# A change to a kernel

A Trainium2 kernel in Tile for eight cores. Each change is traced through the code before it is run; then its result is given, and at the end why.

## The inputs

From the reference program:

~~~python
D_MODEL = 1024
BATCH = 1
SEQ = 2048
DEPTH = 1
CHUNK = 64
Q_BLOCK = 128
EPS = 1e-6
FOX_HEADS = 8
FOX_HD = 64
FOX_W = FOX_HEADS * FOX_HD
MLA_HEADS = 8
MLA_NOPE = 64
MLA_ROPE = 32
MLA_V = 64
Q_LORA = 256
KV_LORA = 128
ROPE_THETA = 10000.0
MLA_W = MLA_HEADS * MLA_V
MIX_W = FOX_W + MLA_W
IN_SIZES = (FOX_W, FOX_W, FOX_W, FOX_HEADS, Q_LORA, KV_LORA, MLA_ROPE)
IN_COLS = int(sum(IN_SIZES))
IN_SPLITS = [int(s) for s in np.cumsum(IN_SIZES)[:-1]]
D_FF = 4 * D_MODEL
kernel_name = "hymba_fox_mla_sqrelu_block"
_drawn_inputs = setup_float32
def setup_float32(seed: int = 0) -> dict:
    key = jax.random.key(0)
    ks = jax.random.split(key, 16)
    L = DEPTH
    def w(k, shape, fan_in):
        return jax.random.normal(k, shape, jnp.float32) * fan_in ** -0.5
    def gain(k, shape):
        return 1.0 + 0.05 * jax.random.normal(k, shape, jnp.float32)
    return {
        "x": jax.random.normal(ks[0], (BATCH, SEQ, D_MODEL), jnp.float32),
        "g_mix": gain(ks[1], (L, D_MODEL)),
        "w_in": w(ks[2], (L, D_MODEL, IN_COLS), D_MODEL),
        "b_f": 3.0 + 0.5 * jax.random.normal(ks[3], (L, FOX_HEADS), jnp.float32),
        "g_q": gain(ks[4], (L, Q_LORA)),
        "w_q_up": w(ks[5], (L, Q_LORA, MLA_HEADS * (MLA_NOPE + MLA_ROPE)), Q_LORA),
        "g_kv": gain(ks[6], (L, KV_LORA)),
        "w_kv_up": w(ks[7], (L, KV_LORA, MLA_HEADS * (MLA_NOPE + MLA_V)), KV_LORA),
        "w_o": w(ks[8], (L, MIX_W, D_MODEL), MIX_W),
        "g_mlp": gain(ks[9], (L, D_MODEL)),
        "w_ff1": w(ks[10], (L, D_MODEL, D_FF), D_MODEL),
        "w_ff2": w(ks[11], (L, D_FF, D_MODEL), D_FF),
        "g_final": gain(ks[12], (D_MODEL,)),
    }
def setup_float32(seed=0):
    import zlib
    import numpy as np
    out = dict(_drawn_inputs(seed))
    spreads = {}
    factors = {'g_mix': 2.825, 'g_q': 8.0, 'g_kv': 8.0, 'g_mlp': 4.827}
    for name, (base, spread) in spreads.items():
        noise = np.random.default_rng([zlib.crc32(name.encode()), seed]).standard_normal(out[name].shape)
        drawn = base * np.exp(spread * noise) if base else spread * noise
        out[name] = __import__('jax').numpy.asarray(drawn.astype(out[name].dtype))
    for name, factor in factors.items():
        out[name] = (out[name] * factor).astype(out[name].dtype)
    return out
def setup_inputs():
    return {k: jnp.asarray(v).astype(jnp.bfloat16) for k, v in setup_float32(0).items()}
~~~

## The kernel

This version passes the check below.

~~~python
from contextlib import ExitStack
import numpy as np
import concourse.bass as bass
from concourse import mybir
from concourse.replica_groups import get_cc_xor_peer_info
F32 = mybir.dt.float32
F16 = mybir.dt.float16
BF = mybir.dt.bfloat16
ALU = mybir.AluOpType
ACT = mybir.ActivationFunctionType
AX = mybir.AxisListType
SAFE = 1e-30
GROUPS = [list(range(8))]
def input_shard_spec():
    return {}
def _consts():
    pos = np.arange(2048, dtype=np.float32)
    inv = (np.float32(10000.0) ** (-np.arange(16, dtype=np.float32) / np.float32(16))).astype(np.float32)
    ang = (pos[:, None] * inv[None, :]).astype(np.float32)
    cos, sin = np.cos(ang).astype(np.float32), np.sin(ang).astype(np.float32)
    c32 = np.concatenate([cos, cos], axis=1).T
    s32 = np.concatenate([sin, sin], axis=1).T
    csT = np.stack([np.tile(c32, (4, 1)), np.tile(s32, (4, 1))], axis=1).reshape(128, 4096)
    csR = np.concatenate([cos, cos, -sin, sin], axis=1).copy()
    ident = np.eye(128, dtype=np.float32)
    q = np.arange(128)[:, None]
    k = np.arange(128)[None, :]
    mf = np.where(k > q, -1e30, 0.0).astype(np.float32)
    mm = np.where((k // 64) > (q // 64), -1e30, 0.0).astype(np.float32)
    big = np.concatenate([ident, mf, mm], axis=1)
    a = np.arange(16) % 2 * 8 + np.arange(16) // 2
    U = (a[:, None] < a[None, :]).astype(np.float32)
    augf = np.zeros((33, 8, 2, 2, 128), np.float32)
    augf[0, :, 0], augf[1, :, 0] = -64.0, -1.0
    augf[2, :, 1], augf[3, :, 1] = 64.0, 1.0
    augf[32, :, 1] = -1.0
    augm = np.zeros((2, 8, 2, 2, 128), np.float32)
    augm[0, :, 1] = -1.0
    augm[1, :, 0, :, 0:64] = 1.0
    augm[1, :, 1, :, 64:128] = -60000.0
    augf, augm = (a.transpose(0, 2, 1, 3, 4) for a in (augf, augm))
    return csT, csR, big, U, augf.reshape(33, 4096), augm.reshape(2, 4096)
def kernel(tc, ins, outs):
    nc = tc.nc
    out = outs[0]
    csT, csR, big_np, U_np, augf_np, augm_np = _consts()
    with ExitStack() as es:
        def sb(name, bufs=1, **kw):
            return es.enter_context(tc.sbuf_pool(name=name, bufs=bufs, **kw))
        main = sb("main")
        qkp = tc.sbuf_pool(name="qk", bufs=1, side="right")
        qk = qkp.__enter__()
        ps = {
            n: es.enter_context(tc.psum_pool(name=f"ps_{n}", bufs=k)) for n, k in (("s", 2), ("g", 2), ("a", 2), ("m", 1), ("f", 1))
        }
        PE, POOL, DVE, ACTE = (getattr(mybir.EngineType, n) for n in ("PE", "Pool", "DVE", "Activation"))
        def pt(n, shape=(128, 512), dt=F32):
            return ps[n].tile(list(shape), dt, name=n)
        turn = [0]
        def pany():
            turn[0] += 1
            return pt("sga"[turn[0] % 3])
        qkf = qk.tile([128, 2, 8, 2, 128], F16, name="QKF")
        qkm = qk.tile([128, 2, 8, 2, 128], F16, name="QKM")
        QKF, QKM = (a[:].rearrange("p w r t i -> p r w t i") for a in (qkf, qkm))
        VALL = qk.tile([128, 8, 2, 2, 65], F16, name="VALL")
        FALL = main.tile([16, 128], F32, name="FALL")
        OTA = main.tile([128, 8, 128], F16, name="OTA")
        OTB = main.tile([128, 8, 128], F16, name="OTB")
        OT = [OTA, OTB]
        YA = nc.dram_tensor("ya", [8, 128, 1024], BF)
        ccs = ExitStack()
        cc = ccs.enter_context(
            tc.collective(
                replica_groups=GROUPS,
                sems=9,
                shared_outs=[qkf[0:64], qkm[0:96], VALL[:], FALL[:], OTA[:], OTB[:], YA[:, :, :]],
            )
        )
        def after(ins, dep):
            if dep is not None:
                tc.add_manual_dep(
                    ins.ins, dep.ins.name,
                    mybir.DependencyInfo(mybir.DependencyClass.Sync, mybir.DependencyReason.DATA), reason="paced load",
                )
        d_big = nc.inline_tensor(big_np.astype(mybir.dt.np(BF)), name="cbig")
        d_U = nc.inline_tensor(U_np, name="cU")
        d_csT = nc.inline_tensor(csT, name="ccsT")
        d_csR = nc.inline_tensor(csR, name="ccsR")
        d_augf = nc.inline_tensor(augf_np.astype(np.float16), name="caugf")
        d_augm = nc.inline_tensor(augm_np.astype(np.float16), name="caugm")
        p1 = tc.sbuf_pool(name="p1", bufs=1, side="right")
        p1c = p1.__enter__()
        bigc = main.tile([128, 384], BF, name="bigc")
        win = p1c.tile([128, 8, 1960], BF, name="win")
        win_d = ins["w_in"][0].rearrange("(k p) c -> p k c", p=128)
        xs = [main.tile([128, 1024], BF, name=f"x{t}") for t in range(2)]
        gall = p1c.tile([19, 128], BF, name="gall")
        warm = p1c.tile([128, 512], BF, name="warm")
        nc.vector.memset(warm[:], 0.0)
        nc.vector.memset(qkf[96:128], 0.0)
        nc.vector.memset(qkm[96:128], 0.0)
        pid = nc.scalar.partition_id()
        for t in range(2):
            nc.scalar.dma_start(out=xs[t][:], in_=ins["x"][0, bass.ds(pid * 128 + t * 1024, 128), :])
        nc.sync.dma_start(out=bigc[:], in_=d_big[:, :])
        nc.sync.dma_start(out=gall[0:8], in_=ins["g_mix"][0].rearrange("(k p) -> k p", p=128))
        nc.sync.dma_start(out=gall[8:10], in_=ins["g_q"][0].rearrange("(k p) -> k p", p=128))
        nc.sync.dma_start(out=gall[10:11], in_=ins["g_kv"][0].rearrange("(k p) -> k p", p=128))
        nc.sync.dma_start(out=gall[11:19], in_=ins["g_mlp"][0].rearrange("(k p) -> k p", p=128))
        nc.sync.dma_start(out=win[:, :, 1536:1960], in_=win_d[:, :, 1536:1960])
        csr = p1c.tile([128, 2, 64], F32, name="csr")
        cst = p1c.tile([128, 2, 2, 128], F32, name="cst")
        bf_ = main.tile([8, 1], F32, name="bf")
        bfh = main.tile([8, 1], BF, name="bfh")
        U = p1c.tile([16, 16], F32, name="U")
        gfin = main.tile([128, 1024], BF, name="gfin")
        pid_g = nc.gpsimd.partition_id()
        nc.gpsimd.dma_start(out=csr[:], in_=d_csR[:, :].rearrange("(t r) c -> r t c", t=2)[bass.ds(pid_g * 128, 128), :, :])
        nc.sync.dma_start(out=bfh[:], in_=ins["b_f"][0].rearrange("(k p) -> k p", p=1))
        for lo in (0, 256, 512, 768):
            nc.sync.dma_start(out=win[:, :, lo:lo + 256], in_=win_d[:, :, lo:lo + 256])
        nc.gpsimd.dma_start(
            out=cst[:].rearrange("p w t i -> p (w t) i"),
            in_=d_csT[:, :].rearrange("c (w r) -> c w r", w=4)[:, :, bass.ds(pid_g * 128, 128)],
        )
        wqr = p1c.tile([128, 2, 8, 96], BF, name="wqr")
        wkr = p1c.tile([128, 8, 2, 64], BF, name="wkr")
        wqn = p1c.tile([128, 2, 512], BF, name="wqn")
        wqp = p1c.tile([128, 2, 2, 256], BF, name="wqp")
        wkv = p1c.tile([128, 2, 8, 64], BF, name="wkv")
        nc.sync.dma_start(
            out=wqr[:].rearrange("p k h c -> p k (h c)"), in_=ins["w_q_up"][0].rearrange("(k p) c -> p k c", p=128)
        )
        nc.sync.dma_start(out=wkr[:].rearrange("p h w d -> p (h w d)"), in_=ins["w_kv_up"][0])
        nc.sync.dma_start(out=U[:], in_=d_U[:, :])
        nc.sync.dma_start(out=qkf[64:97].rearrange("p w r t i -> p (w r t i)"), in_=d_augf[:, :])
        for n, row in enumerate((96, 127)):
            nc.sync.dma_start(out=qkm[row:row + 1].rearrange("p w r t i -> p (w r t i)"), in_=d_augm[n:n + 1, :])
        nc.sync.dma_start(out=win[:, :, 1024:1536], in_=win_d[:, :, 1024:1536])
        idb = bigc[:, 0:128]
        maskf = bigc[:, 128:256]
        maskm = bigc[:, 256:384]
        id16 = main.tile([128, 128], F16, name="id16")
        gT = main.tile([128, 19], F32, name="gT")
        gm, glat, gml = gT[:, 0:8], gT[:, 8:11], gT[:, 11:19]
        mhalf = main.tile([128, 2], F32, name="mhalf")
        one = main.tile([128, 1], F16, name="one")
        ones16 = p1c.tile([16, 128], F32, name="ones16")
        sV = p1c.tile([128, 8, 2, 2, 65], F16, name="sV")
        wA = sb("wA")
        wo = wA.tile([128, 8, 1024], BF, name="wo")
        W1 = [wA.tile([128, 8, 1024], BF, name=f"W1_{c}") for c in range(3)]
        junk = p1c.tile([128, 1024], BF, name="junk")
        def rms(ss, n):
            r = main.tile([128, n], F32, name="rstd", bufs=4)
            nc.gpsimd.tensor_scalar(out=r[:], in0=ss[:], scalar1=1e-6, scalar2=None, op0=ALU.add)
            nc.gpsimd.tensor_tensor(out=r[:], in0=r[:], in1=mhalf[:, 0:n], op=ALU.pow)
            return r
        front = ExitStack()
        front.enter_context(tc.manual_schedule(engines={PE, POOL, DVE, ACTE}))
        wp = pt("a")
        for i in range(10):
            nc.tensor.matmul(wp[:], warm[:, 0:128], warm[:], start=True, stop=True)
        nc.gpsimd.memset(mhalf[:], -0.5)
        nc.gpsimd.memset(ones16[:], 1.0)
        nc.gpsimd.memset(one[:], 1.0)
        nc.gpsimd.memset(sV[:, :, :, :, 64:65], 1.0)
        nc.vector.tensor_copy(id16[:], idb)
        nc.scalar.preload_act_table_set("natural_log_exp_and_others")
        hT = p1c.tile([128, 8, 2, 128], F16, name="hT")
        gp = pt("m", (128, 19), BF)
        nc.tensor.transpose(gp[:], gall[:], bigc[0:19, 0:19])
        for i in range(2):
            nc.tensor.matmul(wp[:], warm[:, 0:128], warm[:], start=True, stop=True)
        for t in range(2):
            ss = main.tile([128, 1], F32, name="ss", bufs=4)
            nc.scalar.activation(junk[:], xs[t][:], ACT.Square, scale=1.0 / 32, accum_out=ss[:])
            r = rms(ss, 1)
            dr = p1c.tile([128, 128], F16, name="dr", bufs=2)
            nc.vector.tensor_scalar(out=dr[:], in0=idb, scalar1=r[:, 0:1], scalar2=None, op0=ALU.mult)
            if t == 0:
                nc.vector.tensor_copy(gT[:], gp[:])
            for e in range(2):
                tp = pt("sg"[e], (128, 4, 128))
                for k in range(4):
                    nc.tensor.matmul(
                        tp[:, k, :], xs[t][:, (e * 4 + k) * 128:(e * 4 + k + 1) * 128], dr[:], start=True, stop=True
                    )
                nc.vector.tensor_tensor(
                    out=hT[:, e * 4:e * 4 + 4, t, :], in0=tp[:],
                    in1=gm[:, e * 4:e * 4 + 4].unsqueeze(2).to_broadcast([128, 4, 128]), op=ALU.mult,
                )
        def hTk(k):
            return hT[:, k].rearrange("p t i -> p (t i)")
        latT = p1c.tile([128, 3, 2, 128], F16, name="latT")
        krT = p1c.tile([128, 2, 128], F16, name="krT")
        z = p1c.tile([8, 256], F32, name="z")
        lns = []
        def latents(t):
            pl = pt("a")
            for k in range(8):
                nc.tensor.matmul(pl[:, 0:424], hT[:, k, t, :], win[:, k, 1536:1960], start=(k == 0), stop=(k == 7))
            ss = main.tile([128, 2], F32, name="ss2", bufs=2)
            nc.scalar.activation(junk[:, 0:256], pl[:, 8:264], ACT.Square, scale=1.0 / 16, accum_out=ss[:, 0:1])
            nc.scalar.activation(
                junk[:, 256:384], pl[:, 264:392], ACT.Square, scale=float(128 ** -0.5), accum_out=ss[:, 1:2]
            )
            r = rms(ss, 2)
            ln = p1c.tile([128, 424], F16, name="ln", bufs=2)
            t1 = p1c.tile([128, 32], F32, name="t1", bufs=2)
            t2 = p1c.tile([128, 32], F32, name="t2", bufs=2)
            nc.vector.tensor_copy(ln[:, 416:424], pl[:, 0:8])
            nc.vector.tensor_tensor(out=t1[:], in0=pl[:, 392:424], in1=csr[:, t, 0:32], op=ALU.mult)
            nc.vector.tensor_tensor(out=t2[:, 0:16], in0=pl[:, 408:424], in1=csr[:, t, 32:48], op=ALU.mult)
            nc.vector.tensor_tensor(out=t2[:, 16:32], in0=pl[:, 392:408], in1=csr[:, t, 48:64], op=ALU.mult)
            nc.vector.tensor_tensor(out=ln[:, 384:416], in0=t1[:], in1=t2[:], op=ALU.add)
            nc.vector.tensor_scalar(out=ln[:, 0:256], in0=pl[:, 8:264], scalar1=r[:, 0:1], scalar2=None, op0=ALU.mult)
            nc.vector.tensor_scalar(out=ln[:, 256:384], in0=pl[:, 264:392], scalar1=r[:, 1:2], scalar2=None, op0=ALU.mult)
            lns.append(ln)
        def latents_T(t):
            ln = lns[t]
            tp = pt("f", (128, 4, 128), F16)
            nc.tensor.transpose(tp[0:40, 3, :], ln[:, 384:424], id16[:])
            for k in range(3):
                nc.tensor.transpose(tp[:, k, :], ln[:, k * 128:(k + 1) * 128], id16[:])
            nc.vector.tensor_scalar(
                out=z[:, t * 128:(t + 1) * 128], in0=tp[32:40, 3, :], scalar1=bf_[:, 0:1], scalar2=None, op0=ALU.add
            )
            nc.vector.tensor_copy(krT[64:96, t, :], tp[0:32, 3, :])
            nc.vector.tensor_tensor(
                out=latT[:, :, t, :], in0=tp[:, 0:3, :], in1=glat.unsqueeze(2).to_broadcast([128, 3, 128]), op=ALU.mult
            )
        def latk(k):
            return latT[:, k].rearrange("p t i -> p (t i)")
        sF = p1c.tile([64, 8, 512], F16, name="sF")
        def foxqk(w, cp):
            pq = pany()
            for j in range(2):
                lo = w * 512 + (cp * 2 + j) * 128
                for k in range(8):
                    nc.tensor.matmul(
                        pq[:, j * 256:(j + 1) * 256], win[:, k, lo:lo + 128], hTk(k), start=(k == 0), stop=(k == 7)
                    )
            pv = pq[:].rearrange("p (j f) -> p j f", j=2)
            dst = sF[:, cp * 4:cp * 4 + 4, w * 256:(w + 1) * 256].rearrange("p (j e) f -> p j e f", e=2)
            nc.scalar.copy(dst[:, :, 0, :], pv[0:64])
            nc.vector.tensor_copy(dst[:, :, 1, :], pv[64:128])
        def send_qk(dst, rows, src, w, sem):
            inc = cc.remote_dma_broadcast_einops(
                dst[0:rows, w].rearrange("p r t i -> p r (t i)"), src[0:rows, :, w * 256:(w + 1) * 256],
                remote_sem=cc.sems[sem], rearrange="R p S f -> S p R f",
            )
            cc.wait_inc(cc.sems[sem], inc, acquire=[dst[0:rows, w]])
        def tok(b):
            return b % 8, b // 8
        SC = (0.125, float(96 ** -0.5))
        order = [(hd, b) for hd in range(2) for b in range(8)]
        order += [(0, 8), (0, 9), (1, 8), (0, 10), (1, 9), (0, 11), (1, 10), (0, 12), (1, 11), (0, 13), (1, 12), (0, 14),
                  (0, 15), (1, 13), (1, 14), (1, 15)]
        m16s, mxs, PTs, avs, o_sb = {}, {}, {}, {}, {}
        def s_unit(i, c, redo=False):
            hd, b = order[i]
            QK = QKF if hd == 0 else QKM
            K = 128 if hd == 0 else 127
            R, t = tok(b)
            q = QK[0:K, R, 0, t, :]
            nch = b // 4 + 1
            if c == 0:
                m16s[i] = main.tile([128, 1], F16, name="m16r" if redo else "m16", bufs=2 if redo else 8)
                if nch > 1:
                    mxs[i] = main.tile([128, 4], F32, name="mxr" if redo else "mx", bufs=2 if redo else 8)
            n = min(4, b + 1 - c * 4)
            Rc, tc_ = tok(c * 4)
            s = pt("s")
            last = c == nch - 1
            if hd == 0:
                nc.tensor.matmul(
                    s[:, 0:n * 128], q, QK[0:K, Rc:Rc + n, 1, tc_, :], start=True, stop=not last, skip_group_check=True
                )
                if last:
                    nc.tensor.matmul(
                        s[:, (n - 1) * 128:n * 128], idb, maskf, start=False, stop=True, skip_group_check=True
                    )
            else:
                m = n - 1 if last else n
                if m:
                    nc.tensor.matmul(s[:, 0:m * 128], q, QK[0:K, Rc:Rc + m, 1, tc_, :], start=True, stop=True)
                if last:
                    nc.tensor.matmul(
                        s[:, m * 128:n * 128], QK[:, R, 0, t, :], QK[:, R, 1, t, :], start=True, stop=True
                    )
            dst = m16s[i][:, 0:1] if nch == 1 else mxs[i][:, c:c + 1]
            nc.vector.tensor_reduce(out=dst, in_=s[:, 0:n * 128], axis=AX.X, op=ALU.max)
            if last and nch > 1:
                nc.vector.tensor_reduce(out=m16s[i][:, 0:1], in_=mxs[i][:, 0:nch], axis=AX.X, op=ALU.max)
        near = {}
        def near_scores(b0):
            m = near[b0] = main.tile([128, 4], F16, name="near", bufs=2)
            for e in range(2):
                s = pt("s")
                for j in range(2):
                    b = b0 + e * 2 + j
                    R, t = tok(b)
                    q = QKF[:, R, 0, t, :]
                    Rp, tp = tok(max(b - 1, 0))
                    for n, (Rk, tk, diag) in enumerate(((Rp, tp, b == 0), (R, t, True))):
                        o = s[:, j * 256 + n * 128:j * 256 + n * 128 + 128]
                        nc.tensor.matmul(o, q, QKF[:, Rk, 1, tk, :], start=True, stop=not diag, skip_group_check=True)
                        if diag:
                            nc.tensor.matmul(o, idb, maskf, start=False, stop=True, skip_group_check=True)
                nc.vector.tensor_reduce(
                    out=m[:, e * 2:e * 2 + 2], in_=s[:].rearrange("p (j k) -> p j k", j=2), axis=AX.X, op=ALU.max
                )
        def near_rows(b0):
            R0, t = tok(b0)
            tp = pt("m", (1, 4, 128), F16)
            for j in range(4):
                nc.tensor.transpose(tp[:, j, :], near[b0][:, j:j + 1], id16[:])
            nc.vector.tensor_copy(QKF[96:97, R0:R0 + 4, 0, t, :], tp[:])
        units = [(i, g) for i, (hd, b) in enumerate(order) for g in range(b // 4 + 1)]
        first = {}
        for u, (i, g) in enumerate(units):
            first.setdefault(i, u)
        latents(0)
        latents(1)
        nc.vector.tensor_copy(bf_[:], bfh[:])
        foxqk(0, 0)
        latents_T(0)
        for k in range(2):
            pr = wqp[:, k].rearrange("p w (h c) -> p w h c", c=32)
            nc.vector.tensor_copy(pr[:, 0], wqr[:, k, :, 64:96])
            nc.vector.tensor_scalar(
                out=pr[:, 1, :, 0:16], in0=wqr[:, k, :, 80:96], scalar1=-1.0, scalar2=None, op0=ALU.mult
            )
            nc.vector.tensor_copy(pr[:, 1, :, 16:32], wqr[:, k, :, 64:80])
        foxqk(0, 1)
        latents_T(1)
        az = p1c.tile([8, 256], F32, name="az")
        lf = p1c.tile([8, 256], F32, name="lf")
        nc.vector.scalar_tensor_tensor(out=az[:], in0=z[:], scalar=-1.0, in1=z[:], op0=ALU.mult, op1=ALU.max)
        nc.scalar.activation(az[:], az[:], ACT.Exp, scale=-1.0)
        nc.scalar.activation(az[:], az[:], ACT.Ln, bias=1.0)
        nc.vector.scalar_tensor_tensor(out=lf[:], in0=z[:], scalar=0.0, in1=az[:], op0=ALU.min, op1=ALU.subtract)
        nc.gpsimd.tensor_copy(wkv[:, 1], wkr[:, :, 1])
        for k in range(2):
            nc.gpsimd.tensor_copy(wqn[:, k].rearrange("p (h c) -> p h c", c=64), wqr[:, k, :, 0:64])
        nc.gpsimd.tensor_copy(wkv[:, 0], wkr[:, :, 0])
        inc = cc.remote_dma_broadcast_einops(
            FALL[:], lf[:], remote_sem=cc.sems[0], rearrange="R S (t i) -> S (R t) i", sizes={"t": 2}
        )
        cc.wait_inc(cc.sems[0], inc, acquire=[FALL[:]])
        sM = p1c.tile([128, 8, 512], F16, name="sM")
        nc.gpsimd.tensor_copy(
            sM[64:96, :, 256:512], krT[64:96].rearrange("p t i -> p (t i)").unsqueeze(1).to_broadcast([32, 8, 256])
        )
        send_qk(qkf, 64, sF, 0, 1)
        foxqk(1, 0)
        foxqk(1, 1)
        send_qk(qkf, 64, sF, 1, 7)
        cs = p1c.tile([16, 128], F32, name="cs")
        def cum():
            nc.vector.tensor_tensor_scan(
                out=cs[:], data0=ones16[:], data1=FALL[:], initial=0.0, op0=ALU.mult, op1=ALU.add
            )
        def forget_rows():
            po = pt("m", (128, 1))
            nc.tensor.matmul(po[0:16, :], U[:], cs[:, 127:128], start=True, stop=True)
            off = main.tile([16, 1], F32, name="off")
            nc.vector.tensor_copy(off[:], po[0:16, :])
            nc.vector.tensor_scalar(out=cs[:], in0=cs[:], scalar1=off[:, 0:1], scalar2=8.0, op0=ALU.add, op1=ALU.mult)
            cp_ = p1c.tile([16, 2, 128], F16, name="cp")
            nc.vector.tensor_scalar(out=cp_[:, 0, :], in0=cs[:], scalar1=1.0 / 64, scalar2=None, op0=ALU.mult)
            nc.vector.scalar_tensor_tensor(
                out=cp_[:, 1, :], in0=cp_[:, 0, :], scalar=-64.0, in1=cs[:], op0=ALU.mult, op1=ALU.add
            )
            for w in range(2):
                for row, side in ((64 + w, 1), (66 + w, 0)):
                    (nc.sync if w else nc.scalar).dma_start(
                        out=qkf[row:row + 1, side].rearrange("p r t i -> p (r t) i"),
                        in_=cp_[:, w, :],
                    )
        for t in range(2):
            pv = pany()
            for k in range(8):
                nc.tensor.matmul(pv[:], hT[:, k, t, :], win[:, k, 1024:1536], start=(k == 0), stop=(k == 7))
            if t == 0:
                cum()
            nc.scalar.copy(sV[:, :, 0, t, 0:64], pv[:].rearrange("p (h d) -> p h d", d=64))
            pv = pany()
            nc.tensor.matmul(pv[:], latT[:, 2, t, :], wkv[:, 1].rearrange("p h d -> p (h d)"), start=True, stop=True)
            if t == 0:
                forget_rows()
            nc.scalar.copy(sV[:, :, 1, t, 0:64], pv[:].rearrange("p (h d) -> p h d", d=64))
        inc = cc.remote_dma_broadcast_einops(
            VALL[:].rearrange("p r w t i -> p r (w t i)"),
            sV[:].rearrange("p r w t i -> p r (w t i)"),
            remote_sem=cc.sems[3],
            rearrange="R p S f -> S p R f",
        )
        cc.wait_inc(cc.sems[3], inc, acquire=[VALL[:]])
        def rope(c):
            pq = pany()
            for w in range(2):
                for k in range(2):
                    nc.tensor.matmul(
                        pq[:, w * 256:(w + 1) * 256], wqp[:, k, w, c * 128:(c + 1) * 128], latk(k),
                        start=(k == 0), stop=(k == 1),
                    )
            tab = p1c.tile([128, 2, 256], F32, name="tab", bufs=2)
            nc.vector.tensor_tensor(
                out=tab[:], in0=pq[:].rearrange("p (w f) -> p w f", w=2), in1=cst[:].rearrange("p w t i -> p w (t i)"),
                op=ALU.mult,
            )
            qr = p1c.tile([128, 256], F16, name="qr", bufs=2)
            nc.vector.tensor_tensor(out=qr[:], in0=tab[:, 0], in1=tab[:, 1], op=ALU.add)
            for j in range(4):
                nc.vector.tensor_copy(sM[64:96, c * 4 + j, 0:256], qr[j * 32:(j + 1) * 32])
        rope(0)
        near_scores(0)
        rope(1)
        near_rows(0)
        for src in range(2):
            if src == 1:
                send_qk(qkm, 96, sM, 0, 2)
            for cp in range(2):
                pk = pany()
                for j in range(2):
                    c = cp * 2 + j
                    o = pk[:, j * 256:(j + 1) * 256]
                    if src == 0:
                        for k in range(2):
                            nc.tensor.matmul(o, wqn[:, k, c * 128:(c + 1) * 128], latk(k), start=(k == 0), stop=(k == 1))
                    else:
                        wk = wkv[:, 0, c * 2:c * 2 + 2].rearrange("p h d -> p (h d)")
                        nc.tensor.matmul(o, wk, latk(2), start=True, stop=True)
                pv = pk[:].rearrange("p (j f) -> p j f", j=2)
                dst = sM[0:64, cp * 4:cp * 4 + 4, src * 256:(src + 1) * 256].rearrange("p (j e) f -> p j e f", e=2)
                nc.scalar.copy(dst[:, :, 0, :], pv[0:64])
                if cp == 0 and src == 0:
                    nc.scalar.copy(dst[:, :, 1, :], pv[64:128])
                else:
                    nc.vector.tensor_copy(dst[:, :, 1, :], pv[64:128])
        send_qk(qkm, 96, sM, 1, 8)
        front.close()
        p1.__exit__(None, None, None)
        wB = sb("wB", reuse_waits="tile")
        W1.append(wB.tile([128, 8, 1024], BF, name="W1_3"))
        W2 = [wB.tile([128, 8, 1024], BF, name=f"W2_{c}") for c in range(3)]
        gate = main.tile([1, 8], F16, name="gate")
        paced = [nc.gpsimd.tensor_copy(gate[:], VALL[0:1, 0, 0, 0, 0:8])] * 3
        def load(o, i):
            dma = nc.sync.dma_start(out=o, in_=i)
            after(dma, paced[-3])
            paced.append(dma)
        wo_d = ins["w_o"][0].rearrange("(a r d) c -> a d r c", a=2, d=64)
        w1_d = ins["w_ff1"][0].rearrange("(k p) f -> p k f", p=128)
        w2_d = ins["w_ff2"][0].rearrange("(k p) c -> p k c", p=128)
        for a in range(2):
            for r in range(0, 8, 4):
                load(wo[a * 64:(a + 1) * 64, r:r + 4], wo_d[a, :, r:r + 4])
        for c in range(4):
            for k in range(0, 8, 2):
                load(W1[c][:, k:k + 2], w1_d[:, k:k + 2, c * 1024:(c + 1) * 1024])
        for c in range(3):
            for k in range(0, 8, 2):
                load(W2[c][:, k:k + 2], w2_d[:, c * 8 + k:c * 8 + k + 2, :])
        load(gfin[:], ins["g_final"][:].partition_broadcast(128))
        att = sb("att", reuse_waits="tile")
        sO = [att.tile([128, 8, 128], F16, name=f"sO{t}") for t in range(2)]
        recs = att.tile([128, 2, 16], F32, name="recs")
        nsafe = att.tile([1, 3], mybir.dt.int32, name="nsafe")
        h2T = [att.tile([128, 8, 128], F16, name=f"h2T{t}") for t in range(2)]
        jk = att.tile([128, 1024], BF, name="jk")
        x1 = [att.tile([128, 1024], F32, name=f"x1_{t}") for t in range(2)]
        def m_unit(i):
            hd, b = order[i]
            R, t = tok(b)
            tp = pt("m", (1, 128), F16)
            nc.tensor.transpose(tp[:], m16s[i][:], id16[:])
            nc.scalar.copy((QKF if hd == 0 else QKM)[96:97, R, 0, t, :], tp[:])
        def g_unit(i, g):
            hd, b = order[i]
            QK = QKF if hd == 0 else QKM
            R, t = tok(b)
            K = 128 if hd == 0 else 127
            q = QK[0:K, R, 0, t, :]
            n = min(4, b + 1 - g * 4)
            big = pt("g")
            for j in range(n):
                kb = g * 4 + j
                Rj, tj = tok(kb)
                o = big[:, j * 128:(j + 1) * 128]
                diag = kb == b
                if diag and hd == 1:
                    nc.tensor.matmul(o, QK[:, R, 1, t, :], QK[:, R, 0, t, :], start=True, stop=True)
                else:
                    nc.tensor.matmul(o, QK[0:K, Rj, 1, tj, :], q, start=True, stop=not diag)
                    if diag:
                        nc.tensor.matmul(o, maskf, idb, start=False, stop=True)
            PT = PTs[i, g] = qk.tile([128, 512], BF, name="PT", bufs=6)
            nc.scalar.activation(PT[:, 0:n * 128], big[:, 0:n * 128], ACT.Exp, scale=SC[hd])
        def a_unit(i, g):
            hd, b = order[i]
            R, t = tok(b)
            n = min(4, b + 1 - g * 4)
            j0, b0 = b % 4, b - b % 4
            if g == 0 and j0 == 0:
                avs[hd, b0] = pt("a", (128, 4, 65))
            av = avs[hd, b0]
            PT = PTs.pop((i, g))
            for j in range(n):
                kb = g * 4 + j
                Rj, tj = tok(kb)
                nc.tensor.matmul(
                    av[:, j0, :], PT[:, j * 128:(j + 1) * 128], VALL[:, Rj, hd, tj, :], start=(kb == 0), stop=(kb == b),
                    skip_group_check=True,
                )
            if b == b0 + 3 and g == b // 4:
                a_out(hd, b0, av)
        def a_out(hd, b0, av):
            rec = recs[:, hd, b0:b0 + 4]
            nc.vector.reciprocal(rec, av[:, :, 64])
            if b0 not in o_sb:
                o_sb[b0] = att.tile([128, 4, 128], F16, name="o", bufs=3)
            nc.vector.tensor_tensor(
                out=o_sb[b0][:, :, hd * 64:(hd + 1) * 64], in0=av[:, :, 0:64],
                in1=rec.unsqueeze(2).to_broadcast([128, 4, 64]), op=ALU.mult,
            )
        spans = ((0, 8), (8, 12), (12, 16))
        oks = {}
        def check(n):
            b0, b1 = spans[n]
            low = att.tile([128, 1], F32, name="low", bufs=2)
            oks[n] = att.tile([128, 1], F16, name="ok", bufs=2)
            nc.vector.tensor_reduce(out=low[:], in_=recs[:, 0, b0:b1], axis=AX.X, op=ALU.min)
            nc.vector.tensor_scalar(out=oks[n][:], in0=low[:], scalar1=SAFE, scalar2=None, op0=ALU.is_ge)
        def count(n):
            p = pt("m", (1, 1))
            nc.tensor.matmul(p[:], oks[n][:], one[:], start=True, stop=True)
            nc.vector.tensor_copy(nsafe[:, n:n + 1], p[:])
        def guard(n):
            b0, b1 = spans[n]
            R0, t = tok(b0)
            v = nc.values_load(nsafe[0:1, n:n + 1], engines=[PE, ACTE, DVE])
            with tc.If(v < 128):
                nc.vector.memset(QKF[96:97, R0:R0 + b1 - b0, 0, t, :], 0.0)
                for c0 in range(b0, b1, 4):
                    redo(c0)
        def redo(b0):
            R0, t = tok(b0)
            for b in range(b0, b0 + 4):
                i = order.index((0, b))
                for c in range(b // 4 + 1):
                    s_unit(i, c, True)
                m_unit(i)
            av = pt("f", (128, 4, 65))
            for kb in range(b0 + 4):
                Rk, tk = tok(kb)
                j0 = max(0, kb - b0)
                big = pt("s")
                nc.tensor.matmul(
                    big[:, j0 * 128:512], QKF[:, Rk, 1, tk, :], QKF[:, R0 + j0:R0 + 4, 0, t, :], start=True,
                    stop=kb < b0, skip_group_check=True,
                )
                if kb >= b0:
                    nc.tensor.matmul(
                        big[:, j0 * 128:(j0 + 1) * 128], maskf, idb, start=False, stop=True, skip_group_check=True
                    )
                nc.scalar.activation(jk[:, j0 * 128:512], big[:, j0 * 128:512], ACT.Exp, scale=SC[0])
                for j in range(j0, 4):
                    nc.tensor.matmul(
                        av[:, j, :], jk[:, j * 128:(j + 1) * 128], VALL[:, Rk, 0, tk, :], start=kb == 0, stop=kb == b0 + j,
                        skip_group_check=True,
                    )
            a_out(0, b0, av)
        def o_unit(b0):
            tp = pt("f", (128, 4, 128), F16)
            for j in range(4):
                nc.tensor.transpose(tp[:, j, :], o_sb[b0][:, j, :], id16[:])
            R, t = tok(b0)
            nc.vector.tensor_copy(sO[t][:, R:R + 4, :], tp[:])
        u2 = att.tile([128, 32, 128], BF, name="u2")
        def exchange_o(t):
            inc = cc.remote_dma_broadcast_einops(
                OT[t][:], sO[t][:], remote_sem=cc.sems[4 + t], rearrange="R p S f -> S p R f"
            )
            cc.wait_inc(cc.sems[4 + t], inc, acquire=[OT[t][:]])
        def proj_o(t, c):
            p = pt("s" if t else "f")
            for r in range(8):
                nc.tensor.matmul(p[:], OT[t][:, r, :], wo[:, r, c * 512:(c + 1) * 512], start=(r == 0), stop=(r == 7))
            nc.vector.tensor_tensor(
                out=x1[t][:, c * 512:(c + 1) * 512], in0=p[:], in1=xs[t][:, c * 512:(c + 1) * 512], op=ALU.add
            )
            if c == 0:
                return
            ss = main.tile([128, 1], F32, name="ss", bufs=4)
            nc.scalar.activation(jk[:], x1[t][:], ACT.Square, scale=1.0 / 32, accum_out=ss[:])
            r = rms(ss, 1)
            h2[t] = att.tile([128, 1024], F16, name="h2", bufs=1)
            nc.vector.tensor_scalar(out=h2[t][:], in0=x1[t][:], scalar1=r[:, 0:1], scalar2=None, op0=ALU.mult)
        h2 = {}
        def h2_T(t):
            tp = pt("f", (128, 8, 128), F16)
            for k in range(8):
                nc.tensor.transpose(tp[:, k, :], h2[t][:, k * 128:(k + 1) * 128], id16[:])
            nc.vector.tensor_tensor(
                out=h2T[t][:], in0=tp[:], in1=gml.unsqueeze(2).to_broadcast([128, 8, 128]), op=ALU.mult
            )
        def ff1(t, f0, n, p):
            for j in range(n):
                f = f0 + j
                for k in range(8):
                    nc.tensor.matmul(
                        p[:, j * 128:(j + 1) * 128], W1[f // 8][:, k, (f % 8) * 128:(f % 8 + 1) * 128], h2T[t][:, k, :],
                        start=(k == 0), stop=(k == 7),
                    )
            r = att.tile([128, 512], F16, name="r", bufs=2)
            if t == 0 and f0 % 4 == 0:
                nc.vector.tensor_scalar(
                    out=r[:, 0:n * 128], in0=p[:, 0:n * 128], scalar1=0.0, scalar2=None, op0=ALU.max
                )
            else:
                nc.scalar.activation(r[:, 0:n * 128], p[:, 0:n * 128], ACT.Relu)
            nc.gpsimd.tensor_tensor(
                out=u2[:, f0:f0 + n, :].rearrange("p a b -> p (a b)"), in0=r[:, 0:n * 128], in1=r[:, 0:n * 128],
                op=ALU.mult,
            )
        def ff2_new(t):
            return dict(ss=main.tile([128, 4], F32, name="ssf", bufs=2), xg=att.tile([128, 1024], F32, name="xg"), n=0)
        def ff2(p, lo, w, f0=0, f1=32):
            for f in range(f0, f1):
                nc.tensor.matmul(
                    p[:, 0:w], u2[:, f, :], W2[f // 8][:, f % 8, lo:lo + w], start=(f == 0), stop=(f == 31),
                    skip_group_check=True,
                )
        def ff2_out(t, p, lo, w, st):
            xc = x1[t][:, lo:lo + w]
            nc.vector.tensor_tensor(out=xc, in0=p[:, 0:w], in1=xc, op=ALU.add)
            n = st["n"]
            nc.scalar.activation(jk[:, 0:w], xc, ACT.Square, scale=1.0 / 32, accum_out=st["ss"][:, n:n + 1])
            st["n"] = n + 1
            if lo + w < 1024:
                nc.vector.tensor_tensor(out=st["xg"][:, lo:lo + w], in0=xc, in1=gfin[:, lo:lo + w], op=ALU.mult)
            else:
                st["last"] = lo
        def finish(t, st):
            ss = main.tile([128, 1], F32, name="ss", bufs=4)
            nc.vector.tensor_reduce(out=ss[:], in_=st["ss"][:, 0:st["n"]], axis=AX.X, op=ALU.add)
            r = rms(ss, 1)
            y = att.tile([128, 1024], BF, name="y", bufs=1)
            lo = st["last"]
            nc.scalar.mul(y[:, 0:256], st["xg"][:, 0:256], r[:, 0:1])
            nc.vector.tensor_scalar(
                out=y[:, 256:lo], in0=st["xg"][:, 256:lo], scalar1=r[:, 0:1], scalar2=None, op0=ALU.mult
            )
            nc.vector.scalar_tensor_tensor(
                out=y[:, lo:], in0=x1[t][:, lo:], scalar=r[:, 0:1], in1=gfin[:, lo:], op0=ALU.mult, op1=ALU.mult
            )
            rows = out[0, t * 1024:(t + 1) * 1024, :].rearrange("(r p) f -> p r f", p=128)
            if t == 0:
                inc = cc.remote_dma_broadcast_einops(
                    YA[:, :, :].rearrange("r p f -> p r f"), y[:], remote_sem=cc.sems[6], repeat="R p f -> S p R f"
                )
                cc.wait_inc(cc.sems[6], inc, acquire=[YA[:, :, :]])
                nc.sync.dma_start(out=rows.rearrange("p r f -> r p f"), in_=YA[:, :, :])
                return
            nc.sync.dma_start(out=rows[:, 0, :], in_=y[:])
            got = W1[0]
            near, far = range(1, 4), range(4, 8)
            for arm in tc.SwitchCoreId([POOL]):
                rank = arm.logical % 8
                routes = {
                    r: get_cc_xor_peer_info(arm.logical - rank + r, r, node_id_4=arm.node_id_4) for r in range(1, 8)
                }
                if rank:
                    to = routes[rank]
                    c2.remote_dma(
                        got[:, rank, :], y[:], remote_sem=c2.sems[0 if rank in near else 1], pid=to.peer_pid,
                        routing_id=to.peer_routing_id, dma_engine_mask=to.peer_dma_mask,
                    )
                else:
                    c2.wait_entry_barrier(synchronizes=[got[:]])
                    for n, rs in enumerate((near, far)):
                        c2.wait_inc(
                            c2.sems[n], sum(bin(routes[r].peer_dma_mask).count("1") for r in rs),
                            acquire=[got[:, rs[0]:rs[-1] + 1, :]],
                        )
            for rs in (near, far):
                nc.sync.dma_start(out=rows[:, rs[0]:rs[-1] + 1, :], in_=got[:, rs[0]:rs[-1] + 1, :])
        back = ExitStack()
        back.enter_context(tc.manual_schedule(engines={PE}))
        LEAD, MLEAD, LAG = 7, 2, 2
        fill = {}
        def at(u, what):
            fill.setdefault(u, []).append(what)
        def send_a():
            o_unit(0)
            o_unit(4)
            exchange_o(0)
        def done(hd, b):
            i = order.index((hd, b))
            return first[i] + b // 4 + LAG
        su = [u for u in range(len(units)) if order[units[u][0]][0]]
        mi = [i for i in range(len(order)) if order[i][0]]
        for b0 in (4, 8, 12):
            u = first[order.index((0, b0))]
            at(max(0, u - 5), lambda b0=b0: near_scores(b0))
            at(max(1, u - 3), lambda b0=b0: near_rows(b0))
        for n, (b0, b1) in enumerate(spans):
            u = done(0, b1 - 1)
            at(u, lambda n=n: check(n))
            at(u + 3, lambda n=n: count(n))
            at(u + 7, lambda n=n: guard(n))
        u = done(1, 7)
        at(u + 1, send_a)
        at(u + 10, lambda: proj_o(0, 0))
        at(u + 12, lambda: proj_o(0, 1))
        at(u + 18, lambda: h2_T(0))
        for n in range(16):
            at(u + 20 + 2 * n, lambda n=n: ff1(0, 2 * n, 2, pt("f")))
        at(done(1, 11) + 2, lambda: o_unit(8))
        for u in range(len(units) + LAG):
            while su and su[0] <= u + LEAD:
                s_unit(*units[su.pop(0)])
            while mi and first[mi[0]] <= u + MLEAD:
                m_unit(mi.pop(0))
            if u < len(units):
                g_unit(*units[u])
            if u >= LAG:
                a_unit(*units[u - LAG])
            for what in fill.pop(u, ()):
                what()
        o_unit(12)
        exchange_o(1)
        qkp.__exit__(None, None, None)
        late = sb("late", side="right", reuse_waits="tile")
        W2.append(late.tile([128, 8, 1024], BF, name="W2_3"))
        for k in range(0, 8, 2):
            load(W2[3][:, k:k + 2], w2_d[:, 24 + k:24 + k + 2, :])
        for u in sorted(fill):
            for what in fill[u]:
                what()
        st0 = ff2_new(0)
        pa, pb = pt("g"), pt("a")
        ff2(pa, 0, 512, 0, 24)
        proj_o(1, 0)
        proj_o(1, 1)
        ff2(pb, 512, 512, 0, 24)
        h2_T(1)
        ff2(pa, 0, 512, 24, 32)
        ff2_out(0, pa, 0, 512, st0)
        ff2(pb, 512, 512, 24, 32)
        ff2_out(0, pb, 512, 512, st0)
        finish(0, st0)
        for f0 in range(0, 32, 4):
            ff1(1, f0, 4, pany())
        ccs.close()
        with tc.collective(replica_groups=GROUPS, sems=2, shared_outs=[W1[0][:]]) as c2:
            st1 = ff2_new(1)
            for lo, w in ((0, 512), (512, 256), (768, 256)):
                p = pany()
                ff2(p, lo, w)
                ff2_out(1, p, lo, w, st1)
            finish(1, st1)
        back.close()
~~~

## The check

Each version is built for the chip and then run in the instruction-level simulator with its race detector on. The run must end, and the outputs must be finite and agree with the reference within bounds. A version can fail by a data race, a semaphore race, a deadlock, NaN or inf, wrong values, a read of memory that it has not written, or a refusal by the build. The simulator fills memory that was never written with NaN and refuses most reads of bytes that still belong to an earlier tile. Tile gives a tile its slot at its first write; tiles of one tag take their slots in the order in which the code first writes them, while other ready work may be reordered; a deadlock over slots is found when the kernel is built.

## Change 1, to the kernel above

~~~diff
--- before.py
+++ after.py
@@ -369,29 +369,71 @@
             off = main.tile([16, 1], F32, name="off")
             nc.vector.tensor_copy(off[:], po[0:16, :])
             nc.vector.tensor_scalar(out=cs[:], in0=cs[:], scalar1=off[:, 0:1], scalar2=8.0, op0=ALU.add, op1=ALU.mult)
-            cp_ = p1c.tile([16, 2, 128], F16, name="cp")
-            nc.vector.tensor_scalar(out=cp_[:, 0, :], in0=cs[:], scalar1=1.0 / 64, scalar2=None, op0=ALU.mult)
+            cp_ = p1c.tile([64, 128], F16, name="cp")
+            nc.vector.tensor_scalar(out=cp_[0:16], in0=cs[:], scalar1=1.0 / 64, scalar2=None, op0=ALU.mult)
             nc.vector.scalar_tensor_tensor(
-                out=cp_[:, 1, :], in0=cp_[:, 0, :], scalar=-64.0, in1=cs[:], op0=ALU.mult, op1=ALU.add
-            )
+                out=cp_[32:48], in0=cp_[0:16], scalar=-64.0, in1=cs[:], op0=ALU.mult, op1=ALU.add
+            )
+            for row, side, w, q in ((64, 1, 0, nc.sync), (66, 0, 0, nc.scalar), (65, 1, 1, nc.sync), (67, 0, 1, nc.scalar)):
+                q.dma_start(
+                    out=qkf[row:row + 1, side].rearrange("p r t i -> p (r t) i"), in_=cp_[w * 32:w * 32 + 16, :]
+                )
+        def rope_mm(c):
+            pq = pany()
             for w in range(2):
-                for row, side in ((64 + w, 1), (66 + w, 0)):
-                    (nc.sync if w else nc.scalar).dma_start(
-                        out=qkf[row:row + 1, side].rearrange("p r t i -> p (r t) i"),
-                        in_=cp_[:, w, :],
-                    )
-        for t in range(2):
+                for k in range(2):
+                    nc.tensor.matmul(
+                        pq[:, w * 256:(w + 1) * 256], wqp[:, k, w, c * 128:(c + 1) * 128], latk(k),
+                        start=(k == 0), stop=(k == 1),
+                    )
+            return pq
+        def rope_out(c, pq):
+            tab = p1c.tile([128, 2, 256], F32, name="tab", bufs=2)
+            nc.vector.tensor_tensor(
+                out=tab[:], in0=pq[:].rearrange("p (w f) -> p w f", w=2), in1=cst[:].rearrange("p w t i -> p w (t i)"),
+                op=ALU.mult,
+            )
+            qr = p1c.tile([128, 256], F16, name="qr", bufs=2)
+            nc.vector.tensor_tensor(out=qr[:], in0=tab[:, 0], in1=tab[:, 1], op=ALU.add)
+            for j in range(4):
+                nc.vector.tensor_copy(sM[64:96, c * 4 + j, 0:256], qr[j * 32:(j + 1) * 32])
+        def nope_mm(src, cp):
+            pk = pany()
+            for j in range(2):
+                c = cp * 2 + j
+                o = pk[:, j * 256:(j + 1) * 256]
+                if src == 0:
+                    for k in range(2):
+                        nc.tensor.matmul(o, wqn[:, k, c * 128:(c + 1) * 128], latk(k), start=(k == 0), stop=(k == 1))
+                else:
+                    wk = wkv[:, 0, c * 2:c * 2 + 2].rearrange("p h d -> p (h d)")
+                    nc.tensor.matmul(o, wk, latk(2), start=True, stop=True)
+            return pk
+        def nope_out(src, cp, pk):
+            pv = pk[:].rearrange("p (j f) -> p j f", j=2)
+            dst = sM[0:64, cp * 4:cp * 4 + 4, src * 256:(src + 1) * 256].rearrange("p (j e) f -> p j e f", e=2)
+            nc.scalar.copy(dst[:, :, 0, :], pv[0:64])
+            if src == 0:
+                nc.scalar.copy(dst[:, :, 1, :], pv[64:128])
+            else:
+                nc.vector.tensor_copy(dst[:, :, 1, :], pv[64:128])
+        def v_fox(t):
             pv = pany()
             for k in range(8):
                 nc.tensor.matmul(pv[:], hT[:, k, t, :], win[:, k, 1024:1536], start=(k == 0), stop=(k == 7))
-            if t == 0:
-                cum()
             nc.scalar.copy(sV[:, :, 0, t, 0:64], pv[:].rearrange("p (h d) -> p h d", d=64))
+        def v_mla(t):
             pv = pany()
             nc.tensor.matmul(pv[:], latT[:, 2, t, :], wkv[:, 1].rearrange("p h d -> p (h d)"), start=True, stop=True)
-            if t == 0:
-                forget_rows()
             nc.scalar.copy(sV[:, :, 1, t, 0:64], pv[:].rearrange("p (h d) -> p h d", d=64))
+        v_fox(0)
+        cum()
+        v_mla(0)
+        forget_rows()
+        pr = [rope_mm(c) for c in range(2)]
+        rope_out(0, pr[0])
+        v_fox(1)
+        v_mla(1)
         inc = cc.remote_dma_broadcast_einops(
             VALL[:].rearrange("p r w t i -> p r (w t i)"),
             sV[:].rearrange("p r w t i -> p r (w t i)"),
@@ -399,48 +441,16 @@
             rearrange="R p S f -> S p R f",
         )
         cc.wait_inc(cc.sems[3], inc, acquire=[VALL[:]])
-        def rope(c):
-            pq = pany()
-            for w in range(2):
-                for k in range(2):
-                    nc.tensor.matmul(
-                        pq[:, w * 256:(w + 1) * 256], wqp[:, k, w, c * 128:(c + 1) * 128], latk(k),
-                        start=(k == 0), stop=(k == 1),
-                    )
-            tab = p1c.tile([128, 2, 256], F32, name="tab", bufs=2)
-            nc.vector.tensor_tensor(
-                out=tab[:], in0=pq[:].rearrange("p (w f) -> p w f", w=2), in1=cst[:].rearrange("p w t i -> p w (t i)"),
-                op=ALU.mult,
-            )
-            qr = p1c.tile([128, 256], F16, name="qr", bufs=2)
-            nc.vector.tensor_tensor(out=qr[:], in0=tab[:, 0], in1=tab[:, 1], op=ALU.add)
-            for j in range(4):
-                nc.vector.tensor_copy(sM[64:96, c * 4 + j, 0:256], qr[j * 32:(j + 1) * 32])
-        rope(0)
+        rope_out(1, pr[1])
+        pq = [nope_mm(0, c) for c in range(2)]
+        for c in range(2):
+            nope_out(0, c, pq[c])
+        send_qk(qkm, 96, sM, 0, 2)
         near_scores(0)
-        rope(1)
+        pk = [nope_mm(1, c) for c in range(2)]
         near_rows(0)
-        for src in range(2):
-            if src == 1:
-                send_qk(qkm, 96, sM, 0, 2)
-            for cp in range(2):
-                pk = pany()
-                for j in range(2):
-                    c = cp * 2 + j
-                    o = pk[:, j * 256:(j + 1) * 256]
-                    if src == 0:
-                        for k in range(2):
-                            nc.tensor.matmul(o, wqn[:, k, c * 128:(c + 1) * 128], latk(k), start=(k == 0), stop=(k == 1))
-                    else:
-                        wk = wkv[:, 0, c * 2:c * 2 + 2].rearrange("p h d -> p (h d)")
-                        nc.tensor.matmul(o, wk, latk(2), start=True, stop=True)
-                pv = pk[:].rearrange("p (j f) -> p j f", j=2)
-                dst = sM[0:64, cp * 4:cp * 4 + 4, src * 256:(src + 1) * 256].rearrange("p (j e) f -> p j e f", e=2)
-                nc.scalar.copy(dst[:, :, 0, :], pv[0:64])
-                if cp == 0 and src == 0:
-                    nc.scalar.copy(dst[:, :, 1, :], pv[64:128])
-                else:
-                    nc.vector.tensor_copy(dst[:, :, 1, :], pv[64:128])
+        for c in range(2):
+            nope_out(1, c, pk[c])
         send_qk(qkm, 96, sM, 1, 8)
         front.close()
         p1.__exit__(None, None, None)
~~~

### Trace

1. Hunks in order.
 - `cp_` changes from `[16, 2, 128]` to `[64, 128]` F16. The high part goes to partitions 0:16 and the remainder to 32:48.
 - The four row DMAs become a loop over `(row, side, w, q)`, with side 1 on `nc.sync` and side 0 on `nc.scalar`.
 - `rope` splits into `rope_mm`/`rope_out`, the nope loop into `nope_mm`/`nope_out`, and the V loop into `v_fox`/`v_mla`. All still draw from `pany()`, so the order of PSUM tags s, g, a shifts.
 - New order: `v_fox(0)`, `cum`, `v_mla(0)`, `forget_rows`, both `rope_mm`, `rope_out(0)`, `v_fox(1)`, `v_mla(1)`, VALL send, `rope_out(1)`, nope 0, send on sem 2, `near_scores(0)`, `nope_mm(1,·)`, `near_rows(0)`, `nope_out(1,·)`, send on sem 8.
 - The copy for `src == 0, cp == 1` moves from DVE to ACT.

2. Is the new `cp_` operand legal? `out=cp_[32:48], in0=cp_[0:16], ..., in1=cs[:]` has two SBUF inputs that both start at partition 0, so `is_A` from the Trainium skill's VectorE page (two SBUF inputs starting in different quadrants) is false. The output starts at 32, a quadrant boundary, and spans 16 lanes, as `in0` does. `qr[j * 32:(j + 1) * 32]` into `sM[64:96]` already uses a shifted output on the same engine. The immediate is -64.0, and no pointer scalar is involved.

3. Who writes what the DMAs read? w=0 reads `cp_[0:16, :]`, written by `tensor_scalar`. w=1 reads `cp_[32:48, :]`, written by `scalar_tensor_tensor`. Partitions 16:32 and 48:64 are never written and never read. The free size per partition drops from 512 B to 256 B, so space does not grow.

4. Do the rows keep their meaning? The old loop gave, for w=0, (64, side 1) and (66, side 0); for w=1, (65, 1) and (67, 0). The tuple list gives (64,1,w0), (66,0,w0), (65,1,w1), (67,0,w1), the same set.
 `augf` puts -64 and -1 in rows 64 and 65 on side 0, and 64 and 1 in rows 66 and 67 on side 1. Each multiplies the matching high or remainder part on the opposite side. The destination is `[1, 16, 128]` with index r*2+t. The source is 16 rows of 128, and FALL rows are `(R t)`. The values agree.
 These writes overlap the earlier `d_augf` DMA into `qkf[64:97]`. That is a write-after-write through the same tile, which Tile orders with a semaphore whichever queue issues it.

5. PSUM slots, by counting `turn`. Before the hunk, four `foxqk` calls took turns 1 to 4: g, a, s, g. Next come:
 - `v_fox(0)` 5=a, `v_mla(0)` 6=s, `rope_mm(0)` 7=g, `rope_mm(1)` 8=a;
 - `v_fox(1)` 9=s, `v_mla(1)` 10=g, `nope_mm(0,0)` 11=a, `nope_mm(0,1)` 12=s;
 - two near tiles on s, then `nope_mm(1,0)` 13=g and `nope_mm(1,1)` 14=a.

 Each tag has two slots, so it is enough for each tile that the one two earlier in its tag is released; below, "needs" names that one.

6. Can a held pair of tiles block PE on a reader that stands later? Turn 7 needs g turn 1, read by the `foxqk(0,0)` copies. Turn 8 needs a turn 2, also a `foxqk` copy. Turn 9 needs s turn 3, and turn 10 needs g turn 4. All those readers precede the hunk.
 Turn 11 needs a turn 5, read by the ACT copy in `v_fox(0)`. Turn 12 needs s turn 6, read by the ACT copy in `v_mla(0)`. Near tile 1 needs s turn 9 (`v_fox(1)` copy). Near tile 2 needs s turn 12, read by `nope_out(0, 1, pq[1])`, which is written before `near_scores`.
 Turn 13 needs g turn 7, read by `rope_out(0, pr[0])`. Turn 14 needs a turn 8, read by `rope_out(1, pr[1])`, also written before. No tile waits on a reader behind its own write.

7. Fixed engine orders across PE, DVE and ACT. DVE order: scan, `off`, `cs`, two `cp_` writes, `rope_out(0)`, `rope_out(1)`, near reduces, near row copy, `nope_out(1)` halves.
 The near row copy waits for the transposes, which stand after `nope_mm(1,·)` on PE. Those matmuls need only turns 7 and 8, freed by the two `rope_out` calls earlier on DVE. So there is no cycle.
 On ACT, the DMA triggers for rows 66 and 67 wait for the `cp_` writes, which need FALL, `cs` and the `po` matmul. That matmul stands on PE ahead of `rope_mm`. ACT's earlier copies, turns 5 and 6, do not depend on those triggers. The `m` slot for `po` follows `gp`, whose copy to `gT` is long past. `near_rows` takes `m` after `off` is read.

8. Could cross-core waits become circular? FALL's send precedes the hunk on every core. Sends then keep the order VALL (sem 3), `qkm` w=0 (sem 2), `qkm` w=1 (sem 8), each followed by its own `wait_inc`. Each semaphore still has one send and one wait per core.
 The VALL send needs the `sV` copies of t=0 and t=1, all written before it. `near_scores` needs both qkf receipts and the four row DMAs, and all of those sends were issued earlier. Which engine carries `wait_inc` is not printed, but the relative order is unchanged.

9. Is `sM` complete at each send? Send w=0 reads `sM[0:96, :, 0:256]`. Rows 64:96 come from `rope_out(0)` for heads 0–3 and `rope_out(1)` for 4–7. Rows 0:64 come from `nope_out(0, 0/1)`: heads `cp*4` to +4, both e halves, now all on ACT.
 Send w=1 reads columns 256:512: `krT` filled rows 64:96 on gpsimd, and `nope_out(1,·)` fills 0:64 before the send. Every byte has a writer ahead of it.

10. Accumulation and engine collisions. `rope_mm` opens w=0 with `start=(k == 0)`, closes it, then opens w=1 in other columns of the same bank. A finished group is only read afterwards, so the cleared bits that the skill's PSUM page describes for `first_mm` do no harm. In `nope_out(1)` ACT reads partitions 0:64 and DVE reads 64:128, which are separate quadrants.

11. Names and removed code. `pr`, `pq` and `pk` at kernel scope are lists, while the helpers bind their own locals. No later closure reads the old `pv`, `src` or loop `t` from the removed loops. `tab` and `qr` have two buffers for two `rope_out` calls. `rope_mm` reads `wqp`, whose writes stand before. `near_scores(0)` still precedes `near_rows(0)`, so the row-96 write follows its reads.

12. Weighing. No fault was found. The riskiest new access is the remainder write to `cp_[32:48]` and its DMA read. It closes on `in_=cp_[w * 32:w * 32 + 16, :]`, which names exactly the written rows. The riskiest ordering is two rope tiles held at once, closed by `rope_out(1, pr[1])` standing before the `nope_mm(1,·)` that reuses its tag. The forecast is that the version passes.

Verdict before the run: it passes the check (chance of passing: 90 in 100).

### Result

The version passed the check.

## Why change 1 passed

A near version read memory that it had not written, or went out of bounds:

~~~text
concourse.bass_interp.WorkerFailure: Worker process crashed during simulation: 3 (exit code 1), 4 (exit code 1), 5 (exit code 1), 6 (exit code 1), 7 (exit code 1), 8 (exit code 1)
Worker 3 raised ValueError: cp_441: access pattern [[4096, 2], [1, 2048]] at element offset 0, with 2-byte elements, spans bytes [0, 4096) of each partition, counted from the tensor's first byte there, but the tensor's bytes there are [0, 256). On trn2 a run past the end does not wrap into the next partition: it lands on whatever is allocated after the tensor in the same one. Keep the access inside the tensor, or allocate one tensor that covers the whole range
[cut]
~~~

From that version to this one:

~~~diff
--- before.py
+++ after.py
@@ -375,8 +375,7 @@
                 out=cp_[32:48], in0=cp_[0:16], scalar=-64.0, in1=cs[:], op0=ALU.mult, op1=ALU.add
             )
-            for row, side in ((64, 1), (66, 0)):
-                nc.sync.dma_start(
-                    out=qkf[row:row + 2, side].rearrange("p r t i -> p (r t) i"),
-                    in_=cp_[:].rearrange("(w a) i -> w a i", w=2)[:, 0:16, :],
+            for row, side, w, q in ((64, 1, 0, nc.sync), (66, 0, 0, nc.scalar), (65, 1, 1, nc.sync), (67, 0, 1, nc.scalar)):
+                q.dma_start(
+                    out=qkf[row:row + 1, side].rearrange("p r t i -> p (r t) i"), in_=cp_[w * 32:w * 32 + 16, :]
                 )
         def rope_mm(c):
~~~

The version holds because each row DMA keeps the source's partition walk in dim 0. `in_=cp_[w * 32:w * 32 + 16, :]` steps one row of 128 F16 elements across 16 partitions, each giving 256 bytes, and `scalar_tensor_tensor` or `tensor_scalar` has written exactly those partitions.

That is where it could most easily break. The near version took both halves in one DMA through `cp_[:].rearrange("(w a) i -> w a i", w=2)[:, 0:16, :]`. There `w` became dim 0 with step 32 × 128 = 4096. The 16 rows of `a` (step 128) and `i` (128 elements) merged into one run of 2048 elements.

The message shows `[[4096, 2], [1, 2048]]`: bytes [0, 4096) of each partition, where `cp_` has [0, 256). The message says that a run past the end does not wrap into the next partition, and the Trainium skill's SBUF and DMA pages give the rule behind it: partitions come from dim 0 alone, and a later step stays inside the partition. By those pages the near version would build and read unrelated bytes on a chip (not run).

The reordered PSUM tiles also hold: each reused tag waits on a reader written earlier, for example `rope_out(1, pr[1])` before the `nope_mm(1,·)` that reuses its tag.

The trace in hindsight. The forecast was right. Step 12 decided it by naming `in_=cp_[w * 32:w * 32 + 16, :]`, with step 3 on who writes those rows. It closed on the rows being written. It did not test that the 16 partitions are dim 0, the property the near version lacked. The recounted turns, slots, 512 B and 256 B all agree. Step 8 left open "Which engine carries `wait_inc` is not printed"; settled: by default it executes nothing and holds no engine, and later accesses to the acquired buffers wait. The pass settles the doubt about slot cycles when the kernel is built, and that about unwritten reads in the simulator only; it says nothing of such reads on the chip.

To carry over. When a DMA gathers several partition blocks of one SBUF tile, write out its access pattern as [step, count]: the partitions must all lie in dim 0, and a later dim that steps whole rows runs past the row's end in the same partition.
